# A change to a kernel

A Trainium2 kernel in Tile. Each change is traced through the code before it is run; then its result is given, and at the end why.

## The inputs

From the reference program:

~~~python
D_MODEL = 1024
BATCH = 1
SEQ = 1024
DEPTH = 1
NSA_HEADS = 8
NSA_KV_HEADS = 2
NSA_HEAD_DIM = 64
NSA_GROUP = NSA_HEADS // NSA_KV_HEADS
NSA_WIDTH = NSA_HEADS * NSA_HEAD_DIM
NSA_KV_WIDTH = NSA_KV_HEADS * NSA_HEAD_DIM
CMP_BLOCK = 32
CMP_STRIDE = 16
CMP_HIDDEN = 256
SEL_BLOCK = 64
N_SELECT = 8
WINDOW = 512
QUERY_BLOCK = 64
GDN_HEADS = 4
GDN_HEAD_DIM = 128
GDN_WIDTH = GDN_HEADS * GDN_HEAD_DIM
GDN_CONV = 4
GDN_CHUNK = 64
MIX_WIDTH = NSA_WIDTH + GDN_WIDTH
D_FF = 2816
FFN_CONV = 3
EPS = 1e-6
SPLIT_SIZES = (NSA_WIDTH, 6 * NSA_KV_WIDTH, 3 * NSA_HEADS, 3 * GDN_WIDTH, GDN_WIDTH, GDN_HEADS, GDN_HEADS)
IN_WIDTH = sum(SPLIT_SIZES)
SPLIT_POINTS = tuple(int(v) for v in np.cumsum(SPLIT_SIZES)[:-1])
kernel_name = "hymba_nsa_gdn_convffn"
_drawn_inputs = setup_inputs
def setup_inputs(seed: int = 0) -> dict:
    key = jax.random.key(seed)
    ks = jax.random.split(key, 24)
    L = DEPTH
    f32 = jnp.float32
    nrm = lambda k, shape, scale: jax.random.normal(k, shape, f32) * scale
    dt = jnp.exp(jax.random.uniform(ks[13], (L, GDN_HEADS), f32, np.log(1e-3), np.log(1e-1)))
    return {
        "x": nrm(ks[0], (BATCH, SEQ, D_MODEL), 1.0),
        "norm_mix": 1.0 + nrm(ks[1], (L, D_MODEL), 0.02),
        "w_in": nrm(ks[2], (L, D_MODEL, IN_WIDTH), D_MODEL ** -0.5),
        "cmp_pos_k": nrm(ks[3], (L, CMP_BLOCK, NSA_HEAD_DIM), 0.1),
        "cmp_pos_v": nrm(ks[4], (L, CMP_BLOCK, NSA_HEAD_DIM), 0.1),
        "cmp_k_w1": nrm(ks[5], (L, CMP_BLOCK * NSA_HEAD_DIM, CMP_HIDDEN), (CMP_BLOCK * NSA_HEAD_DIM) ** -0.5),
        "cmp_k_b1": nrm(ks[6], (L, CMP_HIDDEN), 0.01),
        "cmp_k_w2": nrm(ks[7], (L, CMP_HIDDEN, NSA_HEAD_DIM), CMP_HIDDEN ** -0.5),
        "cmp_v_w1": nrm(ks[8], (L, CMP_BLOCK * NSA_HEAD_DIM, CMP_HIDDEN), (CMP_BLOCK * NSA_HEAD_DIM) ** -0.5),
        "cmp_v_b1": nrm(ks[9], (L, CMP_HIDDEN), 0.01),
        "cmp_v_w2": nrm(ks[10], (L, CMP_HIDDEN, NSA_HEAD_DIM), CMP_HIDDEN ** -0.5),
        "nsa_norm": 1.0 + nrm(ks[11], (L, NSA_WIDTH), 0.02),
        "gdn_conv": nrm(ks[12], (L, GDN_CONV, 3 * GDN_WIDTH), GDN_CONV ** -0.5),
        "gdn_a_log": jnp.log(jax.random.uniform(ks[14], (L, GDN_HEADS), f32, 1.0, 16.0)),
        "gdn_dt_bias": dt + jnp.log(-jnp.expm1(-dt)),
        "gdn_norm": 1.0 + nrm(ks[15], (L, GDN_HEAD_DIM), 0.02),
        "w_out": nrm(ks[16], (L, MIX_WIDTH, D_MODEL), MIX_WIDTH ** -0.5),
        "norm_ffn": 1.0 + nrm(ks[17], (L, D_MODEL), 0.02),
        "ffn_up": nrm(ks[18], (L, D_MODEL, 2 * D_FF), D_MODEL ** -0.5),
        "ffn_conv": nrm(ks[19], (L, FFN_CONV, 2 * D_FF), FFN_CONV ** -0.5),
        "ffn_down": nrm(ks[20], (L, D_FF, D_MODEL), D_FF ** -0.5),
        "norm_final": 1.0 + nrm(ks[21], (D_MODEL,), 0.02),
    }
def setup_inputs(seed=0):
    import zlib
    import numpy as np
    out = dict(_drawn_inputs(seed))
    spreads = {}
    factors = {'cmp_pos_k': 2.844,
     'cmp_k_b1': 8.0,
     'cmp_v_b1': 5.808,
     'nsa_norm': 4.494,
     'gdn_norm': 8.0,
     'norm_ffn': 4.633,
     'norm_final': 2.748}
    for name, (base, spread) in spreads.items():
        noise = np.random.default_rng([zlib.crc32(name.encode()), seed]).standard_normal(out[name].shape)
        drawn = base * np.exp(spread * noise) if base else spread * noise
        out[name] = jnp.asarray(drawn.astype(out[name].dtype))
    for name, factor in factors.items():
        out[name] = (out[name] * factor).astype(out[name].dtype)
    return out
~~~

## The kernel

This version passes the check below. Parts that the changes do not touch are left out, as marked.

~~~python
from contextlib import ExitStack
import numpy as np
import concourse.bass as bass
import concourse.tile as tile
from concourse import mybir
from concourse._compat import with_exitstack
F32 = mybir.dt.float32
F32R = mybir.dt.float32r
AF = mybir.ActivationFunctionType
ALU = mybir.AluOpType
AX = mybir.AxisListType
PSUM = bass.MemoryType.PSUM
DRAM = bass.MemoryType.DRAM
P = 128
SEQ = 1024
NT = SEQ // P
DM = 1024
NK = DM // P
D_FF = 2816
NFF = D_FF // P
EPS = 1e-6
NEG = -1.0e30
V_NMIX, V_NNSA, V_NGDN, V_NFFN = 0, 8, 12, 13
V_GCONV = 21
V_FCONV = V_GCONV + 12 * 4
V_B1 = V_FCONV + 44 * 3
V_POS = V_B1 + 4
V_END = V_POS + 32
C_ID, C_U, C_CO, C_C0, C_C1, C_GM, C_DM, C_ZI = 0, 128, 256, 384, 512, 640, 704, 768
C_WM = 1024
C_CM = C_WM + 640
C_RV = C_CM + NT * 64
C_SK = C_RV + 1
C_SA = C_SK + 4 * 16
C_END = C_SA + 4 * 16
def shape_constants():
# ... lines 37 to 53 left out
    n = np.arange(64)
    for t in range(NT):
        q = t * P + i
        c[:, C_CM + t * 64:C_CM + (t + 1) * 64] = np.where(16 * n[None, :] + 31 <= q[:, None], 0.0, NEG)
    c[:, C_RV] = i >= 31
    j = np.arange(16)[None, :]
    for t in range(4, NT):
        cur = (2 * t + i // 64)[:, None]
        forced = (j == 0) | (j == cur) | (j == cur - 1)
# ... lines 63 to 66 left out
ORDER = (7, 6, 5, 4, 3, 2, 1, 0)
EARLY = 4
HALVES = ((1, (7, 6, 5, 4)), (0, (3, 2, 1, 0)))
class Ctx:
    pass
def interleave(gens, part=None):
    live = [[0, n, g] for g, n in gens]
    while live:
        e = min(live, key=lambda e: (e[0] + 0.5) / e[1])
        e[0] += 1
        if next(e[2], live) is live or (e[2] is part and e[0] >= e[1]):
            live.remove(e)
def bc(ap, axis, n):
    ap = ap.unsqueeze(axis)
    shape = list(ap.shape)
    shape[axis] = n
    return ap.broadcast_to(shape)
def split_weight(K, src, n=1024, low=None, pool=None, tags=("wh", "wl"), bufs=None, wr=None):
    nc = K.nc
    raw = (wr or K.wr).tile([P, n], F32, name="w_raw", tag="raw")
    nc.sync.dma_start(raw, src)
    pool, bufs = pool or K.wp, bufs or 2
    wh = pool.tile([P, n], F32R, name="w_h", tag=tags[0], bufs=bufs)
    nc.scalar.activation(wh, raw, AF.Copy)
    wl = pool.tile([P, n], F32R, name="w_l", tag=tags[1], bufs=bufs)
    (low or nc.gpsimd).tensor_tensor(out=wl, in0=raw, in1=wh.bitcast(F32), op=ALU.subtract)
    return wh, wl
def mm3(nc, out, terms):
    n = len(terms)
    for i, (ah, al, bh, bl) in enumerate(terms):
        nc.tensor.matmul(out, ah, bh, start=(i == 0), stop=False)
        nc.tensor.matmul(out, ah, bl, start=False, stop=False)
        nc.tensor.matmul(out, al, bh, start=False, stop=(i == n - 1))
def rsqrt_col(K, out, in_, n, scale, bias):
    nc = K.nc
    nc.vector.tensor_scalar(out=out, in0=in_, scalar1=scale, scalar2=bias, op0=ALU.mult, op1=ALU.add)
    nc.gpsimd.tensor_tensor(out=out, in0=out, in1=K.mhalf[:, 0:n], op=ALU.pow)
def norm_transpose(K, tiles, get_tile, put, pool, psum, tag, banks, xtile=None):
# ... lines 105 to 107 left out
    def transpose(k, j):
        if k not in ps:
            ps[k] = psum.tile([P, 512], F32, name="nt_ps", tag=tag)
        nc.tensor.transpose(ps[k][:, j * P:(j + 1) * P], xs[j][:, k * P:(k + 1) * P], K.ident)
    for i in tiles:
        j = i % 4
        xt = get_tile(i)
        xn = xtile(j) if xtile else pool.tile([P, DM], F32, name="nt_xn", tag="nt_xn", bufs=5)
        norm_tile(K, xt, xn, pool)
        xs[j] = xn
        for k in range(min(NK, banks)):
            transpose(k, j)
    for k in range(NK):
# ... lines 121 to 124 left out
def norm_tile(K, xt, xn, pool):
    nc = K.nc
    ss = pool.tile([P, 1], F32, name="nt_ss", tag="ss", bufs=4)
    nc.scalar.activation(xn, xt, AF.Square, accum_out=ss)
    rs = pool.tile([P, 1], F32, name="nt_rs", tag="rs", bufs=4)
    rsqrt_col(K, rs, ss, 1, 1.0 / DM, EPS)
    nc.vector.tensor_scalar(out=xn, in0=xt, scalar1=rs, scalar2=None, op0=ALU.mult)
def norm_one(K, xt, pool, psum, put):
    xn = pool.tile([P, DM], F32, name="nt_xn", tag="nt_xn", bufs=5)
    norm_tile(K, xt, xn, pool)
    for k0 in range(0, NK, 4):
        ps = psum.tile([P, 4, P], F32, name="nt_ps", tag="px")
        for k in range(4):
            K.nc.tensor.transpose(ps[:, k, :], xn[:, (k0 + k) * P:(k0 + k + 1) * P], K.ident)
        for k in range(4):
            put(k0 + k, ps[:, k, :])
def put_parts(K, h, l, ps, g):
    K.nc.scalar.activation(h, ps, AF.Copy, scale=g)
    K.nc.vector.scalar_tensor_tensor(out=l, in0=ps, scalar=g, in1=h.bitcast(F32), op0=ALU.mult, op1=ALU.subtract)
def proj_block(K, w, b):
    wh, wl = w
    ps = K.pp.tile([P, 512], F32, name="proj_ps", tag="proj")
    d = slice(b * 512, (b + 1) * 512)
    mm3(K.nc, ps, [(wh[:, k * P:(k + 1) * P], wl[:, k * P:(k + 1) * P], K.hH[:, k, d], K.hL[:, k, d])
                   for k in range(NK)])
    return ps
def gdn_gates(K, b):
# ... lines 152 to 154 left out
    t = lambda n, shape=(P, 4, 4): tp.tile(list(shape), F32, name=n, tag=n)
# ... lines 156 to 184 left out
    ps = K.pg.tile([P, 4, 16], F32, name="g_ps", tag="ga", bufs=1)
# ... lines 186 to 190 left out
    pt = K.pg.tile([16, P], F32, name="g_pt", tag="ga", bufs=1)
# ... lines 192 to 195 left out
def transposed(K, src):
    ps = K.pg.tile([P, 4, P], F32, name="tr_ps", tag="ga", bufs=1)
    for h in range(4):
        K.nc.tensor.transpose(ps[:, h, :], src[:, h, :], K.ident)
    return ps
def junk(K):
    return K.gt.tile([P, P], F32, name="junk", tag="junk")
def gdn_pre(K, p):
    nc = K.nc
    sts = []
    ug = K.gt.tile([P, 8, 64], F32, name="ug", tag="ug", bufs=1)
    nc.gpsimd.tensor_tensor(out=ug, in0=bc(K.gmask, 1, 8), in1=bc(K.g[:, 8 * p:8 * p + 8], 2, 64), op=ALU.mult)
    dps = K.pg.tile([P, 8, 64], F32, name="nd_ps", tag="ga", bufs=1)
    nc.tensor.matmul(dps, K.cst[:, C_CO - P:C_CO], ug, start=True, stop=True)
    nc.scalar.activation(ug, dps, AF.Exp)
    for t in (2 * p, 2 * p + 1):
        st = Ctx()
        sts.append(st)
        kq = K.gl.tile([P, 2, 4, P], F32, name="kq", tag="kq", bufs=4)
        nc.sync.dma_start(kq, K.d_kqv[:, 0:2, :, t * P:(t + 1) * P])
        sm = K.gs.tile([P, 8, 4], F32, name="sm", tag="sm", bufs=8)
        dt = ug[:, t % 2 * 4:t % 2 * 4 + 4]
        kk = K.pg.tile([P, 4, 2, 64], F32, name="kk_ps", tag="ga", bufs=1)
        B = K.gp.tile([P, 4, 64], F32, name="B", tag="B")
# ... lines 220 to 234 left out
        at = K.gp.tile([P, 4, 64], F32, name="at", tag="at", bufs=6)
# ... lines 236 to 243 left out
def gdn_scale(K, t, st):
# ... lines 245 to 248 left out
    vT = K.gl.tile([P, 4, P], F32, name="vT", tag="vT", bufs=1)
    nc.sync.dma_start(vT, K.d_kqv[:, 2, :, tok])
    gb = K.gl.tile([P, 4, P], F32, name="gb", tag="gb", bufs=1)
# ... lines 252 to 256 left out
    keg = K.gp.tile([P, 4, P], F32, name="keg", tag="keg", bufs=2)
    nc.vector.tensor_tensor(out=keg, in0=kp, in1=bc(K.eg[:, hs], 2, P), op=ALU.mult)
    kt = K.gp.tile([P, 4, P], F32, name="kt", tag="kt")
    nc.vector.tensor_tensor(out=kt, in0=kp, in1=bc(sm[:, 4, :], 2, P), op=ALU.mult)
    vp = transposed(K, vT)
    vv = K.gp.tile([P, 4, P], F32, name="vv", tag="vv")
    nc.vector.tensor_tensor(out=vv, in0=vp, in1=bc(sm[:, 3, :], 2, P), op=ALU.mult)
    wq = K.gp.tile([P, 4, 2 * P], F32, name="wq", tag="wq")
    nc.gpsimd.tensor_tensor(out=wq[:, :, 64:192], in0=st.kq[:, 1], in1=gb, op=ALU.mult)
    st.kt, st.wq, st.keg, st.vv = kt, wq, keg, vv
def gdn_blocks(K, p):
    nc = K.nc
    db, dz = K.d_blk[p % 2], K.d_z[p % 2]
    bb = K.gt.tile([P, 32, 32], F32, name="bb", tag="bb")
    nc.sync.dma_start(bb, bc(db.rearrange("t b h j i -> (t b h) j i"), 1, 4))
    z = K.gt.tile([P, 8, 32], F32, name="zb", tag="zb")
    nc.vector.tensor_copy(z, K.zinit)
    for j in range(31):
        na, n = min(8, j + 1), 31 - j
        tmp = K.gt.tile([P, 8, 32], F32, name="ztmp", tag="ztmp", bufs=1)
        nc.vector.tensor_tensor(out=tmp[:, 0:na, 0:n], in0=bc(z[:, 0:na, j], 2, n), in1=bc(bb[:, j, j + 1:32], 1, na),
# ... lines 278 to 281 left out
def gdn_solve(K, t, st):
# ... lines 283 to 291 left out
    qps = K.pg.tile([P, 4, 32], F32, name="q_ps", tag="gb", bufs=2)
# ... lines 293 to 298 left out
    xps = K.pg.tile([P, 4, 32], F32, name="x_ps", tag="gb", bufs=2)
# ... lines 300 to 306 left out
    ups = K.pg.tile([P, 4, P], F32, name="u_ps", tag="gb", bufs=2)
    for h in range(4):
        nc.tensor.matmul(ups[:, h, :], Z[:, h, :], vv[:, h, :], start=True, stop=True)
    wps = K.pg.tile([P, 4, P], F32, name="w_ps", tag="gb", bufs=2)
# ... lines 311 to 316 left out
def gdn_scan(K, t, st):
    nc = K.nc
    o = st.u
    o2 = K.ps.tile([P, 4, P], F32, name="o_ps", tag="so")
    ab = K.gt.tile([P, 4, 2, 64], F32, name="ab", tag="ab", bufs=1)
    nc.gpsimd.tensor_tensor(out=ab, in0=bc(st.at, 2, 2), in1=bc(K.cst[:, 0:P].rearrange("p (c i) -> p c i", c=2), 1, 4),
                            op=ALU.mult)
    vn = K.gt.tile([P, 4, P], F32, name="vn", tag="vn", bufs=1)
    for c in range(2):
        r = slice(64 * c, 64 * c + 64)
        ro = slice(64 - 64 * c, 128 - 64 * c)
        m = K.ps.tile([P, 4, P], F32, name="m_ps", tag="sm")
# ... lines 329 to 332 left out
        S = K.gt.tile([P, 4, P], F32, name="S", tag="S", bufs=2)
        nc.gpsimd.tensor_tensor(out=S, in0=K.S, in1=bc(K.egl[:, c, t * 4:(t + 1) * 4], 2, P), op=ALU.mult)
        s2 = K.ps.tile([P, 4, P], F32, name="s_ps", tag="ss")
# ... lines 336 to 338 left out
        K.S = S
# ... lines 340 to 343 left out
def gdn_out(K, t, st):
# ... lines 345 to 353 left out
    ps = K.pg.tile([P, 4, P], F32, name="ot_ps", tag="gb", bufs=2)
# ... lines 355 to 357 left out
    mx = K.gl.tile([P, 4, P], F32, name="zT", tag="zT", bufs=1)
# ... lines 359 to 364 left out
def conv_block(K, ct, b):
# ... lines 366 to 368 left out
    raw = K.scr.tile([P, 3 + 512], F32, name="cv_raw", tag="cv_raw")
    if b == 0:
        nc.gpsimd.memset(raw[:, 0:3], 0.0)
    else:
        nc.gpsimd.tensor_copy(raw[:, 0:3], K.tail[:, ct, :])
    nc.scalar.activation(raw[:, 3:], ps, AF.Copy)
    if b == 0:
        nc.gpsimd.tensor_copy(K.tail[:, ct, :], raw[:, 512:515])
    tap = lambda j: K.vec[:, V_GCONV + ct * 4 + j:V_GCONV + ct * 4 + j + 1]
    acc = K.scr.tile([P, 512], F32, name="cv_acc", tag="cv_acc")
    nc.scalar.activation(acc, ps, AF.Copy, scale=tap(3))
    for j in (2, 1, 0):
        nc.vector.scalar_tensor_tensor(out=acc, in0=raw[:, j:j + 512], scalar=tap(j), in1=acc,
                                       op0=ALU.mult, op1=ALU.add)
    th = K.scr.tile([P, 512], F32, name="cv_th", tag="cv_th")
# ... lines 384 to 386 left out
def value_block(K, tiles, ws, pool, psum):
    nc = K.nc
    for i in tiles:
        ps = psum.tile([P, 288], F32, name="vg_ps", tag="vg")
# ... lines 391 to 397 left out
        vs = pool.tile([P, 256], F32, name="vs", tag="vs")
# ... lines 399 to 401 left out
def value_weights(K, pool, j):
    nc = K.nc
    n = min(3, NK - 3 * j) * 288
    return split_weight(K, K.A["w_vg"][:, j * 864:j * 864 + n], n, nc.gpsimd if j else nc.vector, pool, ("vh", "vl"), 3, pool)
def z_tile(K, h):
    nc = K.nc
    w = split_weight(K, K.A["w_z"][h])
    for b in range(2):
        ps = proj_block(K, w, b)
        th = K.scr.tile([P, 512], F32, name="z_th", tag="cv_th")
        nc.scalar.activation(th, ps, AF.Tanh, scale=0.5)
        nc.vector.scalar_tensor_tensor(out=th, in0=th, scalar=1.0, in1=ps, op0=ALU.add, op1=ALU.mult)
        nc.sync.dma_start(K.d_z_act[:, h, b * 512:(b + 1) * 512], th)
def phase_in(K, ctx):
    nc, tc, A = K.nc, K.tc, K.A
    K.pp = ctx.enter_context(tc.tile_pool(name="pp", bufs=2, space=PSUM))
    hp = ctx.enter_context(tc.tile_pool(name="hT", bufs=1, side="right"))
    K.hH = hp.tile([P, NK, SEQ], F32R, name="hH")
    K.hL = hp.tile([P, NK, SEQ], F32R, name="hL")
    with ExitStack() as st:
        px = st.enter_context(tc.tile_pool(name="px", bufs=4, space=PSUM))
        pv = st.enter_context(tc.tile_pool(name="pv", bufs=2, space=PSUM))
        xp = st.enter_context(tc.tile_pool(name="xp", bufs=1, side="right"))
        def get_x(i):
            xt = xp.tile([P, DM], F32, name="xt", tag="xt", bufs=4)
            nc.sync.dma_start(xt, A["x"][i * P:(i + 1) * P, :])
            return xt
        vw = st.enter_context(tc.tile_pool(name="vw", bufs=3, side="right"))
        vsp = st.enter_context(tc.tile_pool(name="vs", bufs=2, side="right"))
# ... lines 431 to 441 left out
        wt = pv.tile([P, 288], F32, name="warm", tag="vg")
# ... lines 443 to 454 left out
    K.scr = scr.enter_context(tc.tile_pool(name="scr", bufs=2, side="right"))
    with ExitStack() as st:
        K.pg = st.enter_context(tc.tile_pool(name="pg", bufs=2, space=PSUM))
        K.ps = st.enter_context(tc.tile_pool(name="psc", bufs=1, space=PSUM))
        mk = lambda n, b: st.enter_context(tc.tile_pool(name=n, bufs=b, side="right"))
        K.gl, K.gp, K.gs, K.gt, gx = mk("gl", 2), mk("gp", 4), mk("gsm", 1), mk("gt", 1), mk("gx", 1)
        K.Zx = []
        for i in range(2):
            K.Zx.append(gx.tile([P, 4, P], F32, name=f"Zx{i}"))
        K.zt = gx.tile([P, 4, 32], F32, name="zt")
        K.qs = gx.tile([P, 4, 32], F32, name="qs")
        for tl in K.Zx + [K.qs]:
            nc.gpsimd.memset(tl, 0.0)
        K.tail = gx.tile([P, 12, 3], F32, name="tail")
        S = K.gt.tile([P, 4, P], F32, name="S", tag="S", bufs=2)
        nc.vector.memset(S, 0.0)
        K.S = S
# ... lines 472 to 479 left out
        for _ in range(4):
            next(fill)
        with tc.high_priority(offset=1200):
            sts = []
            pair = lambda p: [(K, t, sts[t]) for t in (2 * p, 2 * p + 1) if 0 <= t < NT]
            for p in range(-2, NT // 2):
                if p + 2 < NT // 2:
                    sts += gdn_pre(K, p + 2)
                    gdn_blocks(K, p + 2)
# ... lines 489 to 498 left out
    mk = lambda n, b, **kw: K.lctx.enter_context(tc.tile_pool(name=n, bufs=b, **kw))
    kp, vp, K.aq = mk("ks", 1), mk("vst", 1), mk("aq", 2)
    K.kst = [[kp.tile([P, SEQ], F32R, name=f"kst{w}{g}") for g in range(2)] for w in range(2)]
    K.vst = vp.tile([P, NT, 2, 2, P], F32R, name="vst")
    K.cat = vp.tile([P, C_END - C_WM], F32, name="cat")
    nc.sync.dma_start(K.cat, A["consts"][:, C_WM:])
    vr = scr.enter_context(tc.tile_pool(name="vraw", bufs=4, side="right"))
    for j in range(4):
        raw = vr.tile([P, 2, 2, 2, 64], F32, name="v_raw", tag="v_raw")
        nc.sync.dma_start(raw.rearrange("p t b g d -> p t (b g d)"), K.d_v[:, 2 * j:2 * j + 2, :])
        d = slice(2 * j, 2 * j + 2)
        nc.scalar.activation(K.vst[:, d, :, :, 0:64], raw, AF.Copy)
        nc.gpsimd.tensor_tensor(out=K.vst[:, d, :, :, 64:128], in0=raw, in1=K.vst[:, d, :, :, 0:64].bitcast(F32),
                                op=ALU.subtract)
    wk = scr.enter_context(tc.tile_pool(name="wk", bufs=2))
    for w in (1, 0):
        evac_k(K, w, split_weight(K, A["w_ks"][w], pool=wk))
    K.q0 = [query_parts(K, i) for i in ORDER[:2]]
    K.wo = out_weights(K, 0)
def interlaced(K, pool):
    blocks = [compress(K, which, pool) for which in range(2)]
    for step in "z0 z1 z2 z3 c0 q0 c0 c0 c1 q1 c1 c1 q2 q3".split():
        if step[0] == "z":
            z_tile(K, int(step[1]))
        elif step[0] == "q":
            evac_q(K, int(step[1]))
        else:
            next(blocks[int(step[1])], None)
        yield
def evac_q(K, c):
    nc = K.nc
    w = split_weight(K, K.A["w_q"][c])
    for b in range(2):
        ps = proj_block(K, w, b)
        qh = K.scr.tile([P, 512], F32R, name="q_h", tag="cv_th")
        nc.scalar.activation(qh, ps, AF.Copy, scale=0.125)
        ql = K.scr.tile([P, 512], F32R, name="q_l", tag="cv_acc")
        nc.vector.scalar_tensor_tensor(out=ql, in0=ps, scalar=0.125, in1=qh.bitcast(F32), op0=ALU.mult, op1=ALU.subtract)
        for n, q in enumerate((qh, ql)):
            nc.sync.dma_start(K.d_q[:, c, 4 * b:4 * b + 4, n, :], q.bitcast(F32).rearrange("p (t i) -> p t i", i=P))
def evac_k(K, which, w):
    nc = K.nc
    for b in range(2):
        ps = proj_block(K, w, b)
        for g in range(2):
            ks = K.kst[which][g][:, b * 512:(b + 1) * 512]
            src = ps[64 * g:64 * g + 64, :]
            nc.scalar.activation(ks[0:64], src, AF.Copy)
            nc.vector.tensor_tensor(out=ks[64:128], in0=src, in1=ks[0:64].bitcast(F32), op=ALU.subtract)
def compress(K, which, pool):
    nc, A = K.nc, K.A
    w = split_weight(K, A["w_kc"][which])
    T = pool.tile([P, 8, 130], F32, name="cmp_T", tag="cmp_T", bufs=1)
# ... lines 552 to 563 left out
    x = pool.tile([P, 2, P], F32, name="cmp_x", tag="cmp_x", bufs=1)
    bias = pool.tile([P, 2], F32, name="cmp_b", tag="cmp_b", bufs=1)
    th = pool.tile([P, 2, P], F32, name="cmp_t", tag="cmp_t", bufs=1)
    for j in range(2):
        yield
        hp = K.pp.tile([P, 129], F32, name="cmp_ps", tag="proj")
        for o in range(2):
            w1 = K.wr.tile([P, 8, P], F32, name="w1_raw", tag="raw")
# ... lines 572 to 583 left out
    w2 = pool.tile([P, 2, 64], F32, name="w2", tag="w2", bufs=1)
    nc.sync.dma_start(w2, A["w2"][which])
    if which == 0:
        kp = K.pp.tile([64, P], F32, name="kc_ps", tag="proj")
        for j in range(2):
            nc.tensor.matmul(kp, w2[:, j, :], x[:, j, :], start=(j == 0), stop=(j == 1))
        for h in range(2):
            src = kp[:, 64 * h:64 * h + 64]
            nc.scalar.activation(K.kc[0:64, h], src, AF.Copy, scale=0.5)
            nc.vector.scalar_tensor_tensor(out=K.kc[64:128, h], in0=src, scalar=0.5, in1=K.kc[0:64, h].bitcast(F32),
                                           op0=ALU.mult, op1=ALU.subtract)
    else:
        for h in range(2):
            vp = K.pp.tile([64, 64], F32, name="vc_ps", tag="proj")
# ... lines 598 to 602 left out
def query_parts(K, i):
    q = K.aq.tile([P, 2, 4, 2, P], F32R, name="qT", tag="qT")
    for par in range(2):
        for half in range(2):
            K.nc.sync.dma_start(q[64 * half:64 * half + 64, par].bitcast(F32), K.d_q[64 * par:64 * par + 64, :, i])
    return q
def select(K, i, g, q, U):
# ... lines 610 to 612 left out
    sums = K.asm.tile([P, 3, 4], F32, name="sums", tag="sums", bufs=3)
    nmax = K.asm.tile([P, 3, 4], F32, name="nmax", tag="nmax", bufs=3)
    fac = K.asm.tile([P, 3, 4], F32, name="fac", tag="fac", bufs=3)
# ... lines 616 to 618 left out
    sc = K.p_s.tile([P, 4, 64], F32, name="sc_ps", tag="s")
# ... lines 620 to 622 left out
    pc = K.ap.tile([P, 4, 64], F32, name="pc", tag="pc", bufs=3)
    cmask = K.cat[:, C_CM - C_WM + i * 64:C_CM - C_WM + (i + 1) * 64]
    for h in range(4):
        nm = nmax[:, 0, h:h + 1]
        nc.vector.tensor_tensor_reduce(out=pc[:, h, :], in0=sc[:, h, :], in1=cmask, op0=ALU.add, op1=ALU.min,
                                       scale=-1.0, scalar=-NEG, accum_out=nm)
        nc.scalar.activation(pc[:, h, :], pc[:, h, :], AF.Exp, scale=-1.0, bias=nm, accum_out=sums[:, 0, h:h + 1])
# ... lines 630 to 637 left out
    else:
        scale(nc.vector, fac[:, 0, :])
        imp = K.asm.tile([P, 65], F32, name="imp", tag="imp")
        nc.gpsimd.memset(imp[:, 0:1], 0.0)
        nc.vector.tensor_reduce(out=imp[:, 1:65], in_=pc.rearrange("p h n -> p n h"), axis=AX.X, op=ALU.add)
        s = K.asm.tile([P, 16], F32, name="score", tag="score")
# ... lines 644 to 648 left out
        m8 = K.asm.tile([P, 8], F32, name="m8", tag="m8")
        nc.vector.max(out=m8, in_=s)
        eq = K.asm.tile([P, 16], F32, name="eq", tag="eq")
        gt = K.asm.tile([P, 16], F32, name="gt", tag="gt")
        cnt = K.asm.tile([P, 16], F32, name="cnt", tag="cnt")
# ... lines 654 to 658 left out
        bm = K.asm.tile([P, 16], F32, name="bm", tag="bm", bufs=3)
# ... lines 660 to 665 left out
def scores(K, i, g, U):
# ... lines 667 to 670 left out
    def branch(which, lo, hi, h, parts):
# ... lines 672 to 675 left out
        if h % m == 0:
            shared[which] = (K.aps if which else K.ap).tile([P, full], F32, name=nm_, tag=nm_, bufs=(5, 7)[which])
# ... lines 678 to 683 left out
        while c0 < hi:
            c1 = min(hi, c0 + step)
            ps = K.p_s.tile([P, c1 - c0], F32, name="s_ps", tag="s")
            ks = K.kst[0 if which else 1][g]
            nc.tensor.matmul(ps, qH(h), ks[:, c0:c1], start=True, stop=False)
            nc.tensor.matmul(ps, qL(h), ks[:, c0:c1], start=False, stop=True)
            for (a, b, m) in parts:
                a, b = max(a, c0), min(b, c1)
                if a >= b:
                    continue
                o, ii, mm = p[:, a - lo:b - lo], ps[:, a - c0:b - c0], m(a, b)
                if len(mm.shape) == 3:
                    o = o.rearrange("p (j k) -> p j k", k=64)
                    ii = ii.rearrange("p (j k) -> p j k", k=64)
                nc.vector.tensor_tensor_reduce(out=o, in0=ii, in1=mm, op0=ALU.add, op1=ALU.min, scale=-1.0,
                                               scalar=(-NEG if first else nm), accum_out=nm)
                first = False
# ... lines 701 to 728 left out
def values(K, i, g, U):
    nc = K.nc
    pc, pw, pn, lo = U.pc, U.pw, U.pn, U.lo
    po = K.p_o.tile([P, 4, P], F32, name="po", tag="po")
# ... lines 733 to 737 left out
    for n, (src, v, kk) in enumerate(jobs):
        pt = K.p_t.tile([P, 4, P], F32, name="pt", tag="pt")
        for h in range(4):
            nc.tensor.transpose(pt[0:kk, h, :], src[h], K.ident)
        ph = K.apl.tile([P, 4, P], F32R, name="ph", tag="ph", bufs=3)
        pl = K.apl.tile([P, 4, P], F32R, name="pl", tag="pl", bufs=3)
# ... lines 744 to 748 left out
    if i < 4:
        lo_ = K.apl.tile([64, 4, P], F32, name="po_s", tag="po_s", bufs=1)
# ... lines 751 to 755 left out
    hh = K.apl.tile([64, 2, 4, P], F32, name="po_s", tag="po_s", bufs=1)
# ... lines 757 to 761 left out
def nsa_norm(K, i, o):
    nc = K.nc
    sq = K.an.tile([P, 4, P], F32, name="sq", tag="sq")
# ... lines 765 to 768 left out
    ps = K.p_s.tile([P, 1], F32, name="nrm_ps", tag="s")
    nc.tensor.matmul(ps, sq[:, 0], K.ones[:, 0:1], start=True, stop=True)
    r1 = K.an.tile([P, 1], F32, name="r1", tag="r1")
    rsqrt_col(K, r1, ps, 1, 1.0 / 512.0, EPS)
    dg = K.an.tile([P, P], F32, name="dg", tag="dg")
    nc.gpsimd.tensor_scalar(out=dg, in0=K.ident, scalar1=r1, scalar2=1.0, op0=ALU.mult, op1=ALU.mult)
    yield
    rp = K.p_s.tile([P, P], F32, name="rs_ps", tag="s")
    nc.tensor.matmul(rp, K.ones, dg, start=True, stop=True)
    rs = K.an.tile([P, P], F32, name="rs", tag="rs")
# ... lines 779 to 784 left out
def out_weights(K, n):
    return [split_weight(K, K.A["w_out"][n, kp]) for kp in (2, 3)]
def out_gdn(K):
    nc = K.nc
    for n in range(2):
        ws = out_weights(K, n) if n else K.wo
        for i in range(NT):
            mh = K.og.tile([P, 4, 2 * P], F32R, name="mg", tag="mg", bufs=2)
            nc.sync.dma_start(mh.bitcast(F32), K.d_mix[i])
            ps = K.p_t.tile([P, 512], F32, name="og_ps", tag="pt")
            mm3(nc, ps, [(mh[:, k, 0:P], mh[:, k, P:2 * P], ws[k // 2][0][:, (k % 2) * 512:(k % 2) * 512 + 512],
                          ws[k // 2][1][:, (k % 2) * 512:(k % 2) * 512 + 512]) for k in range(4)])
            y = K.og.tile([P, 512], F32, name="og", tag="og", bufs=2)
            nc.sync.dma_start(y, K.A["x"][i * P:(i + 1) * P, n * 512:n * 512 + 512])
            nc.vector.tensor_tensor(out=y, in0=ps, in1=y, op=ALU.add)
            nc.sync.dma_start(K.d_x1[i, :, n * 512:n * 512 + 512], y)
            yield
def out_nsa(K):
    nc = K.nc
    for i in ORDER[:EARLY]:
        tok = slice(i * P, (i + 1) * P)
        mh = K.og.tile([P, 4, 2 * P], F32R, name="mg", tag="mg", bufs=2)
        nc.scalar.activation(mh[:, :, 0:P], K.mix[:, :, tok], AF.Copy)
        nc.gpsimd.tensor_tensor(out=mh[:, :, P:2 * P], in0=K.mix[:, :, tok], in1=mh[:, :, 0:P].bitcast(F32), op=ALU.subtract)
        for n in range(2):
            ws = K.ws[n]
            ps = K.p_t.tile([P, 512], F32, name="og_ps", tag="pt")
            mm3(nc, ps, [(mh[:, k, 0:P], mh[:, k, P:2 * P], ws[k // 2][0][:, (k % 2) * 512:(k % 2) * 512 + 512],
                          ws[k // 2][1][:, (k % 2) * 512:(k % 2) * 512 + 512]) for k in range(4)])
            y = K.og.tile([P, 512], F32, name="og", tag="og", bufs=2)
            nc.sync.dma_start(y, K.d_x1[i, :, n * 512:n * 512 + 512])
            nc.vector.tensor_tensor(out=y, in0=ps, in1=y, op=ALU.add)
            nc.sync.dma_start(K.d_x1[i, :, n * 512:n * 512 + 512], y)
            yield
def phase_attend(K, ctx):
    nc, tc = K.nc, K.tc
    mk = lambda n, b, **kw: ctx.enter_context(tc.tile_pool(name=n, bufs=b, **kw))
# ... lines 822 to 828 left out
    for n in range(-3, 2 * NT + 1):
        todo = []
        if n + 3 < 2 * NT:
            U = Ctx()
            j, U.g = (n + 3) // 2, (n + 3) % 2
            U.i = ORDER[j]
            U.oT = K.an.tile([P, 4, P], F32, name="oT", tag="oT", bufs=3) if U.g == 0 else units[-1].oT
            units.append(U)
            todo.append((select(K, U.i, U.g, qs[j], U), 2))
        if 0 <= n + 1 < 2 * NT:
            U = units[n + 1]
            todo.append((scores(K, U.i, U.g, U), 12))
        if 0 <= n < 2 * NT:
            U = units[n]
            todo.append((values(K, U.i, U.g, U), 1 + min(5, U.i + 1) + U.i + 1))
        if norm is not None:
            todo.append((norm, 3))
            norm = None
        if n == 10:
            og = out_nsa(K)
        todo.append((og, (2 if n < 10 else 1) if n < 2 * NT else 20))
        interleave(todo, og)
        if n == 8:
            K.ws = [[split_weight(K, K.A["w_out"][0, kp]) for kp in range(2)],
                    [split_weight(K, K.A["w_out"][1, kp], pool=K.wn, tags=("oh", "ol"), bufs=2) for kp in range(2)]]
        j = (n + 4) // 2
        if j < NT and len(qs) <= j:
            qs.append(query_parts(K, ORDER[j]))
        if n >= 0 and n % 2:
            norm = nsa_norm(K, units[n].i, units[n].oT)
def phase_out(K):
    nc, tc, A = K.nc, K.tc, K.A
    with ExitStack() as st:
        xp = st.enter_context(tc.tile_pool(name="xo", bufs=2, side="right"))
        po = st.enter_context(tc.tile_pool(name="po4", bufs=4, space=PSUM))
        px = st.enter_context(tc.tile_pool(name="pn2", bufs=4, space=PSUM))
        ws = K.ws
        for b, tiles in HALVES:
            for i in tiles:
                tok = slice(i * P, (i + 1) * P)
                K.x1[i] = row_tile(K, i % 4)
                if i in ORDER[:EARLY]:
                    nc.sync.dma_start(K.x1[i], K.d_x1[i])
                    continue
                mh = xp.tile([P, 4, P], F32R, name="mh", tag="mh")
                ml = xp.tile([P, 4, P], F32R, name="ml", tag="ml")
# ... lines 875 to 878 left out
                xr = xp.tile([P, DM], F32, name="x_res", tag="x_res")
                nc.sync.dma_start(xr, K.d_x1[i])
                for n in range(2):
                    cs = slice(n * 512, n * 512 + 512)
                    ps = po.tile([P, 512], F32, name="out_ps", tag="out")
                    mm3(nc, ps, [(mh[:, k], ml[:, k], ws[n][k // 2][0][:, (k % 2) * 512:(k % 2) * 512 + 512],
                                  ws[n][k // 2][1][:, (k % 2) * 512:(k % 2) * 512 + 512]) for k in range(4)])
                    nc.vector.tensor_tensor(out=K.x1[i][:, cs], in0=ps, in1=xr[:, cs], op=ALU.add)
                nc.sync.dma_start(K.d_x1[i], K.x1[i])
            if b:
                norm_transpose(K, tiles, lambda j: K.x1[j],
# ... lines 890 to 892 left out
def row_tile(K, j):
    n = ("ga", "f_g", "f_u", "ga", "f_g", "f_u", "ga", "acc")[j]
    return K.fw.tile([P, 2 + SEQ], F32, name=n, tag=n, bufs={"ga": 3, "acc": 1}.get(n, 2))[:, 2:]
def norm_second(K):
    nc, tc = K.nc, K.tc
    K.T = [None] * 4
    for j in (1, 2, 0, 3):
        h3 = K.late_pools.enter_context(tc.tile_pool(name=f"h3{j}", bufs=1))
        K.T[j] = [tuple(h3.tile([P, 512], F32R, name=f"t{n}{j}{k}") for n in "hl") for k in range(4)]
    K.us = K.late_pools.enter_context(tc.tile_pool(name="us", bufs=4, side="right"))
    st = ExitStack()
    sp = st.enter_context(tc.tile_pool(name="sums", bufs=1, side="right"))
    px = st.enter_context(tc.tile_pool(name="pn3", bufs=4, space=PSUM))
    b12, s1 = [None] * 4, [None] * 4
    scr = lambda n, bufs: sp.tile([P, 512], F32, name=n, tag=n, bufs=bufs)
    def split(j, k, src):
        h, l = K.T[j][k]
        nc.scalar.activation(h, src, AF.Copy)
        (nc.vector if j == 1 else nc.gpsimd).tensor_tensor(out=l, in0=src, in1=h.bitcast(F32), op=ALU.subtract)
    def add(out, x, j, k, op0, op1):
        nc.vector.tensor_tensor(out=out, in0=x, in1=K.D[j][k][0].bitcast(F32), op=op0)
        nc.vector.tensor_tensor(out=out, in0=out, in1=K.D[j][k][1].bitcast(F32), op=op1)
    def put(k, ps):
        g = K.vec[:, V_NFFN + k:V_NFFN + k + 1]
        if k < 4:
            put_parts(K, *K.T[3][k], ps, g)
            b12[k] = scr("b12", 4)
            nc.scalar.activation(b12[k], ps, AF.Copy, scale=g)
            return
        k -= 4
        put_parts(K, *K.D[2][k], ps, g)
        s2 = s1[k] = scr("s1", 4)
        nc.vector.scalar_tensor_tensor(out=s2, in0=ps, scalar=g, in1=b12[k], op0=ALU.mult, op1=ALU.subtract)
    norm_transpose(K, HALVES[1][1], lambda j: K.x1[j], put, K.fw, px, "px", 4, lambda j: row_tile(K, 4 + j))
    def late():
        for k in range(4):
            split(2, k, s1[k])
            add(b12[k], b12[k], 0, k, ALU.subtract, ALU.subtract)
            split(0, k, b12[k])
            add(s1[k], s1[k], 0, k, ALU.add, ALU.add)
            split(1, k, s1[k])
        st.close()
    def late3(gps):
        for k in range(4):
            w = row_tile(K, 0)[:, 0:512]
            src = [t.bitcast(F32) for t in (K.D[1][k][0], *K.T[1][k], K.D[1][k][1])]
            nc.vector.tensor_tensor(out=w, in0=src[0], in1=src[1], op=ALU.subtract)
            nc.gpsimd.tensor_tensor(out=w, in0=w, in1=src[2], op=ALU.subtract)
            nc.vector.tensor_tensor(out=w, in0=w, in1=src[3], op=ALU.add)
            with tc.issue_after(gps.ins):
                split(3, k, w)
    K.late, K.late3 = late, late3
def mm_more(nc, out, terms, first):
    n = len(terms)
    mm = lambda a, b, start, stop: nc.tensor.matmul(out, a, b, start=start, stop=stop, skip_group_check=not first)
    for i, (ah, al, bh, bl) in enumerate(terms):
        mm(ah, bh, first and i == 0, False)
        mm(ah, bl, False, False)
        mm(al, bh, False, i == n - 1)
def phase_up(K, ctx):
    nc, tc, A = K.nc, K.tc, K.A
    fw, fp = K.fw, K.fp
    t0, t1 = (slice(2 + 512 * b, 514 + 512 * b) for b, _ in HALVES)
    def load(pool, src):
        w = pool.tile([P, DM], F32, name="w_raw", tag="raw", bufs=2)
        nc.sync.dma_start(w, src)
        return w
    def split(src, eng, n=1024):
        h = K.us.tile([P, n], F32R, name="op_h", tag="oh")
        nc.scalar.activation(h, src, AF.Copy)
        l = K.us.tile([P, n], F32R, name="op_l", tag="ol")
        K.last_split = eng.tensor_tensor(out=l, in0=src, in1=h.bitcast(F32), op=ALU.subtract)
        return [(h[:, c:c + 512], l[:, c:c + 512]) for c in range(0, n, 512)]
    D, T = K.D, K.T
    def product(ps, a, b, first=True):
        mm_more(nc, ps, [(a[0][:, k * P:(k + 1) * P], a[1][:, k * P:(k + 1) * P], *b[k]) for k in range(4)], first)
    bank = lambda n: fp.tile([P, 512], F32, name="up_ps", tag=n, bufs=2)
    def comb(out, x, y, op):
        nc.vector.tensor_tensor(out=out, in0=x, in1=y, op=op)
    def copy(out, ps):
        nc.scalar.activation(out, ps, AF.Copy)
    def rows():
        fg, fu = (fw.tile([P, 2 + SEQ], F32, name=n, tag=n, bufs=2) for n in ("f_g", "f_u"))
        nc.gpsimd.memset(fg[:, 0:2], 0.0)
        nc.gpsimd.memset(fu[:, 0:2], 0.0)
        return fg, fu
    def plain(f):
        rg, ru = load(K.wr, A["w_up"][f]), load(K.wr, A["w_up"][NFF + f])
        fg, fu = rows()
        with tc.issue_after(K.gate.ins):
            o = split(rg, nc.gpsimd) + split(ru, nc.gpsimd)
        halves = (t0, (D[0], D[1])), (t1, (T[3], D[2]))
        for dst, c in halves[::-1] if f else halves:
            for out, n in ((fg, 0), (fu, 2)):
                ps = bank("xz"[n // 2])
                product(ps, o[n], c[0])
                product(ps, o[n + 1], c[1], False)
                copy(out[:, dst], ps)
            if f and dst is t1:
                K.late3(K.last_split)
        if f == 0:
            K.late()
        return fg, fu
    def prepare(f):
        rg, ru = load(K.wr, A["w_up"][f]), load(K.fw2, A["w_up"][NFF + f])
        a11, a12, a21, a22 = rg[:, 0:512], rg[:, 512:], ru[:, 0:512], ru[:, 512:]
        o1 = split(rg, nc.gpsimd)
        ss = K.fw2.tile([P, DM], F32, name="ss", tag="ss", bufs=1)
        s2, s3 = ss[:, 0:512], ss[:, 512:]
        comb(s3, a11, a21, ALU.subtract)
        comb(a21, a21, a22, ALU.add)
        comb(s2, a21, a11, ALU.subtract)
        o2 = split(ss, nc.vector)
        o3 = split(ru, nc.vector)
        comb(a12, a12, s2, ALU.subtract)
        o4 = split(a12, nc.vector, 512)
        return (*o1, *o2, *o3, *o4)
    def seven(f, o):
        fg, fu = rows()
        x = bank("x")
        product(x, o[0], D[0])
        copy(fg[:, t0], x)
        z = bank("z")
        product(z, o[1], D[1])
        comb(fg[:, t0], z, fg[:, t0], ALU.add)
        product(x, o[2], T[1], False)
        copy(fu[:, t0], x)
        yield
        z = bank("z")
        product(z, o[3], T[2])
        copy(fu[:, t1], z)
        product(x, o[4], T[0], False)
        comb(fu[:, t1], x, fu[:, t1], ALU.add)
        product(z, o[5], T[3], False)
        comb(fu[:, t0], z, fu[:, t0], ALU.add)
        product(x, o[6], D[2], False)
        copy(fg[:, t1], x)
        yield fg, fu
    def convolve(f, fg, fu):
        ga = row_tile(K, 0)
        acc = row_tile(K, 7)
        for ct, raw, a in ((f, fg, ga), (NFF + f, fu, acc)):
            tap = lambda j: K.vec[:, V_FCONV + ct * 3 + j:V_FCONV + ct * 3 + j + 1]
            nc.scalar.activation(a, raw[:, 2:], AF.Copy, scale=tap(2))
            for j in (1, 0):
                nc.vector.scalar_tensor_tensor(out=a, in0=raw[:, j:j + SEQ], scalar=tap(j), in1=a,
                                               op0=ALU.mult, op1=ALU.add)
            if a is ga:
                nc.scalar.activation(a, a, AF.Silu)
        nc.vector.tensor_tensor(out=ga, in0=ga, in1=acc, op=ALU.mult)
        return ga
    def put_away(j, g0, g1):
        a11, a21, a12, a22 = g0[:, 0:512], g0[:, 512:], g1[:, 0:512], g1[:, 512:]
        s2, s3, s4 = (K.fw2.tile([P, 512], F32, name=n, tag=n, bufs=1) for n in ("so2", "so3", "so4"))
        comb(s3, a11, a21, ALU.subtract)
        comb(a21, a21, a22, ALU.add)
        comb(s2, a21, a11, ALU.subtract)
        comb(s4, a12, s2, ALU.subtract)
        for n, a in enumerate((a11, a12, s2, s3, a21, a22, s4)):
            nc.sync.dma_start(K.d_a[n][:, j], a)
    held = []
    def done(f, r):
        held.append(convolve(f, *r))
        if f % 2:
            put_away(f // 2, *held)
            held.clear()
    for f in range(2):
        r = plain(f)
        if f == 0:
            K.fw2 = K.late_pools.enter_context(tc.tile_pool(name="fw2", bufs=1))
        else:
            ops = prepare(2)
        done(f, r)
    for f in range(2, NFF):
        g = seven(f, ops)
        next(g)
        if f + 1 < NFF:
            ops = prepare(f + 1)
        done(f, next(g))
def phase_down(K, ctx, out):
    nc, tc, A = K.nc, K.tc, K.A
    mk = lambda n, b=1, **kw: ctx.enter_context(tc.tile_pool(name=n, bufs=b, reuse_waits="tile", **kw))
    NJ = NFF // 2
    sps = [mk(f"ds{j}") for j in range(3)]
    xr = mk("dx").tile([P, NT * DM + P], F32, name="x1")[:, 0:NT * DM].rearrange("p (i c) -> p i c", i=NT)
    pairs = [slice(j, min(j + 2, NJ)) for j in range(0, NJ, 2)]
    b11, b21, b12, b22 = quarters = [{} for _ in range(4)]
    sizes = [(q, js) for q in range(4) for js in pairs]
    sizes.insert(8, sizes.pop(11))
    for n, (q, js) in enumerate(sizes):
        if n in (0, 4, 9, 13, 17):
            bp = mk(f"db{n}")
        quarters[q][js.start] = bp.tile([P, js.stop - js.start, 512], F32, name=f"b{q}_{js.start}")
    ap = mk("da", 3, side="right")
    wd = A["w_down"].rearrange("(j r) p c -> r p j c", r=2)
    b = [[(t, js, wd[r][:, js, 512 * c:512 * c + 512]) for js in pairs]
         for t, r, c in ((b11, 0, 0), (b21, 1, 0), (b12, 0, 1), (b22, 1, 1))]
    queue = b[0] + b[1] + [x for p in zip(b[2], b[3]) for x in p]
    def fetch(n):
        for t, js, src in queue[:n]:
            nc.sync.dma_start(t[js.start], src)
        del queue[:n]
    def parts(n, b, js):
        m = js.stop - js.start
        raw = K.wr.tile([P, 2, 512], F32, name="a_raw", tag="raw")[:, 0:m]
        nc.sync.dma_start(raw, K.d_a[n][:, js])
        sps.append(sps.pop(0))
        s = sps[-1].tile([P, 4, 2, 512], F32R, name="d_op", tag="d_op")
        ah, al, bh, bl = (s[:, i, 0:m] for i in range(4))
        nc.scalar.activation(ah, raw, AF.Copy)
        nc.gpsimd.tensor_tensor(out=al, in0=raw, in1=ah.bitcast(F32), op=ALU.subtract)
        nc.scalar.activation(bh, b[js.start], AF.Copy)
        nc.vector.tensor_tensor(out=bl, in0=b[js.start], in1=bh.bitcast(F32), op=ALU.subtract)
        return m, ah, al, bh, bl
    def mm(ps, i, o, first, js):
        m, ah, al, bh, bl = o
        t = slice(i * P, (i + 1) * P)
        one = lambda a, b, start, stop: nc.tensor.matmul(ps, a, b, start=start, stop=stop, skip_group_check=not first)
        for j in range(m):
            one(ah[:, j, t], bh[:, j], first and js is pairs[0] and j == 0, False)
            one(ah[:, j, t], bl[:, j], False, False)
            one(al[:, j, t], bh[:, j], False, js is pairs[-1] and j == m - 1)
    def comb(o, x, y, op, js):
        nc.vector.tensor_tensor(out=o[js.start], in0=x[js.start], in1=y[js.start], op=op)
    def product(n, b, ps, first, before=None):
        for js in pairs:
            if before:
                before(js)
            o = parts(n, b, js)
            fetch(min(n + 1, 2))
            for i in range(4):
                mm(ps[i // 2][:, i % 2], i, o, first, js)
    def add(ps, r, c):
        for h in range(2):
            x = xr[:, 4 * r + 2 * h:4 * r + 2 * h + 2, 512 * c:512 * c + 512]
            nc.vector.tensor_tensor(out=x, in0=x, in1=ps[h], op=ALU.add)
    pxx = ctx.enter_context(tc.tile_pool(name="pdx", bufs=1, space=PSUM, side="right", reuse_waits="tile"))
    X = [pxx.tile([P, 2, 512], F32, name="dn_ps", tag=f"dx{i}") for i in range(2)]
    fetch(3)
    product(0, b11, X, True)
    for i in range(NT):
        nc.sync.dma_start(xr[:, i], K.d_x1[i])
    add(X, 0, 0)
    K.up_psum.close()
    pzz = ctx.enter_context(tc.tile_pool(name="pdz", bufs=1, space=PSUM, reuse_waits="tile"))
    bankz = lambda: [pzz.tile([P, 2, 512], F32, name="dn_ps", tag=f"dz{i}") for i in range(2)]
    Z = bankz()
    product(1, b21, Z, True)
    add(Z, 0, 0)
    def sums(js):
        comb(b12, b22, b12, ALU.subtract, js)
        comb(b11, b12, b11, ALU.add, js)
    product(2, b11, X, False, sums)
    add(X, 1, 0)
    Z = bankz()
    product(3, b12, Z, True)
    add(Z, 1, 1)
    product(4, b12, X, False, lambda js: comb(b12, b22, b11, ALU.subtract, js))
    add(X, 1, 1)
    product(5, b11, Z, False, lambda js: comb(b11, b21, b11, ALU.subtract, js))
    add(Z, 1, 0)
    nf = ap.tile([P, DM], F32, name="nf", bufs=1)
    nc.sync.dma_start(nf, A["norm_final"].broadcast_to([P, DM]))
    sc = ctx.enter_context(tc.tile_pool(name="fin", bufs=4, side="right"))
    def finish(i):
        sq = ap.tile([P, DM], F32, name="sq", tag="sq", bufs=2)
        ss = sc.tile([P, 1], F32, name="ss", tag="ss")
        rs = sc.tile([P, 1], F32, name="rs", tag="rs")
        x = xr[:, i]
        nc.scalar.activation(sq, x, AF.Square, accum_out=ss)
        rsqrt_col(K, rs, ss, 1, 1.0 / DM, EPS)
        nc.vector.scalar_tensor_tensor(out=x, in0=x, scalar=rs, in1=nf, op0=ALU.mult, op1=ALU.mult)
        nc.sync.dma_start(out[i * P:(i + 1) * P, :], x)
    tail = []
    for js in pairs:
        o = parts(6, b22, js)
        if js in pairs[-2:]:
            tail.append((o, js))
            continue
        for i in range(4):
            mm(X[i // 2][:, i % 2], i, o, False, js)
    for i in range(4, NT):
        finish(i)
    for i in range(4):
        for o, js in tail:
            mm(X[i // 2][:, i % 2], i, o, False, js)
        x = xr[:, i, 512:1024]
        nc.vector.tensor_tensor(out=x, in0=x, in1=X[i // 2][:, i % 2], op=ALU.add)
        finish(i)
def load_constants(K):
    nc, A = K.nc, K.A
    nc.sync.dma_start(K.cst, A["consts"][:, P:C_WM])
    nc.sync.dma_start(K.hv, A["headvec"].broadcast_to([P, 8]))
    nc.vector.tensor_scalar(out=K.ngdn, in0=K.vec[:, V_NGDN:V_NGDN + 1], scalar1=0.5, scalar2=None, op0=ALU.mult)
def open_common(K, ctx):
    nc, tc, A = K.nc, K.tc, K.A
    fp = ctx.enter_context(tc.tile_pool(name="vec", bufs=1))
    K.wr = ctx.enter_context(tc.tile_pool(name="wr", bufs=2, side="right"))
    ep = ctx.enter_context(tc.tile_pool(name="early", bufs=1, side="right"))
    cp = K.lctx.enter_context(tc.tile_pool(name="const", bufs=1))
    K.cst = cp.tile([P, C_WM - P], F32, name="cst")
    K.vec = fp.tile([P, V_END], F32, name="vec")
    K.hv = cp.tile([P, 8], F32, name="hv")
    K.ident = ep.tile([P, P], F32, name="ident")
    K.gmask = K.cst[:, C_GM - P:C_GM - P + 64]
    K.dmask = K.cst[:, C_DM - P:C_DM - P + 64]
    K.zinit = K.cst[:, C_ZI - P:C_ZI - P + 256].rearrange("p (a i) -> p a i", a=8)
    K.mhalf = fp.tile([P, 8], F32, name="mhalf")
    nc.vector.memset(K.mhalf, -0.5)
    K.phalf = cp.tile([P, 8], F32, name="phalf")
    nc.vector.memset(K.phalf, 0.5)
    K.ngdn = cp.tile([P, 1], F32, name="ngdn")
    K.G = cp.tile([P, NT, 32], F32, name="G")
    K.sig = cp.tile([P, NT, 28], F32, name="sig")
    for n in ("g", "eg", "egd"):
        setattr(K, n, cp.tile([P, 32], F32, name=n))
    K.kc = cp.tile([P, 2, 64], F32R, name="kc")
    K.vc = cp.tile([64, 2, P], F32R, name="vc")
    K.ones = ep.tile([P, P], F32, name="ones")
    nc.vector.memset(K.ones, 1.0)
    K.egl = cp.tile([P, 2, 32], F32, name="egl")
    dp = ctx.enter_context(tc.tile_pool(name="dram", bufs=1, space=DRAM))
    K.d_kqv = dp.tile([P, 3, 4, SEQ], F32, name="d_kqv")
    K.d_q = dp.tile([P, 4, NT, 2, P], F32, name="d_q")
    K.d_z_act = dp.tile([P, 4, SEQ], F32, name="d_z_act")
    K.d_mix = dp.tile([NT, P, 4, 2 * P], F32, name="d_mix")
    K.d_x1 = dp.tile([NT, P, DM], F32, name="d_x1")
    K.d_a = [dp.tile([P, NFF // 2, 512], F32, name=f"d_a{i}") for i in range(7)]
    K.d_v = dp.tile([P, NT, 256], F32, name="d_v")
    K.d_eg = dp.tile([32, P], F32, name="d_eg")
    K.d_blk = [dp.tile([2, 4, 4, 32, 32], F32, name=f"d_blk{i}") for i in range(2)]
    K.d_z = [dp.tile([2, 4, 4, 32, 32], F32, name=f"d_z{i}") for i in range(2)]
@with_exitstack
def tile_hymba(ctx: ExitStack, tc: tile.TileContext, A, out):
    K = Ctx()
    K.nc, K.tc, K.A = tc.nc, tc, A
    with ExitStack() as mix:
        with ExitStack() as K.lctx:
            open_common(K, ctx)
            K.wp = mix.enter_context(tc.tile_pool(name="wp", bufs=2, side="right"))
            with ExitStack() as st:
                phase_in(K, st)
            ma = mix.enter_context(tc.tile_pool(name="mixa", bufs=1, side="right"))
            K.mix = ma.tile([P, 4, SEQ], F32, name="mix")
            K.wn = mix.enter_context(tc.tile_pool(name="wn", bufs=2, side="right"))
            with ExitStack() as st:
                phase_attend(K, st)
        K.late_pools = ctx.enter_context(ExitStack())
        mk = lambda n: K.late_pools.enter_context(tc.tile_pool(name=n, bufs=1))
        h2, K.fw = [mk(f"h2{j}") for j in range(3)], mk("fw")
        K.x1 = [None] * NT
        K.D = [[(h2[j].tile([P, 512], F32R, name=f"dh{j}{k}"), h2[j].tile([P, 512], F32R, name=f"dl{j}{k}"))
                for k in range(4)] for j in range(3)]
        phase_out(K)
    K.up_psum = ctx.enter_context(ExitStack())
    K.fp = K.up_psum.enter_context(tc.tile_pool(name="fup", bufs=1, space=PSUM))
    norm_second(K)
    phase_up(K, ctx)
    K.late_pools.close()
    phase_down(K, ctx, out)
def lay_out(inp):
    f = lambda n: np.asarray(inp[n])
    out = {}
    out["x"] = f("x").reshape(SEQ, DM)
    w = f("w_in")[0].reshape(NK, P, 3360).transpose(1, 0, 2)
    cols = lambda c0, n: w[:, :, c0:c0 + n]
# ... lines 1259 to 1283 left out
    out["w_up"] = f("ffn_up")[0].reshape(NK, P, 44, P).transpose(2, 1, 0, 3).reshape(44, P, NK * P)
    out["w_down"] = f("ffn_down")[0].reshape(NFF, P, DM)
    out["norm_final"] = f("norm_final").reshape(1, DM)
    out["headvec"] = np.concatenate([f("gdn_a_log")[0], f("gdn_dt_bias")[0]]).reshape(1, 8)
    out["consts"] = shape_constants()
    return {k: np.ascontiguousarray(a) for k, a in out.items()}
_OUTS = [((SEQ, DM), "float32")]
def kernel(**inputs):
# ... lines 1292 to 1294 left out
    arrays, A = {}, {}
    for name, a in lay_out(inputs).items():
        arrays[f"in_{name}_dram"] = a
        A[name] = nc.dram_tensor(f"in_{name}_dram", a.shape, mybir.dt.from_np(a.dtype), kind="ExternalInput").ap()
    out = nc.dram_tensor("out_0_dram", (SEQ, DM), F32, kind="ExternalOutput").ap()
    with tile.TileContext(nc, schedule_with_timeline_sim=True) as tc:
        tile_hymba(tc, A, out)
    r = _run(nc, [arrays], core_ids=[0])
    return r.results[0]["out_0_dram"].reshape(1, SEQ, DM)
~~~

## The check

Each version is built for the chip and then run in the instruction-level simulator with its race detector on. The run must end, and the outputs must be finite and agree with the reference within bounds. A version can fail by a data race, a semaphore race, a deadlock, NaN or inf, wrong values, a read of memory that it has not written, or a refusal by the build. The simulator fills memory that was never written with NaN and refuses most reads of bytes that still belong to an earlier tile. Tile gives a tile its slot at its first write; tiles of one tag take their slots in the order in which the code first writes them, while other ready work may be reordered; a deadlock over slots is found when the kernel is built.

## Change 1, to the kernel above

~~~diff
--- before.py
+++ after.py
@@ -1087,15 +1087,16 @@
     wd = A["w_down"].rearrange("(j r) p c -> r p j c", r=2)
     b = [[(t, js, wd[r][:, js, 512 * c:512 * c + 512]) for js in pairs]
          for t, r, c in ((b11, 0, 0), (b21, 1, 0), (b12, 0, 1), (b22, 1, 1))]
-    queue = b[0] + b[1] + [x for p in zip(b[2], b[3]) for x in p]
+    queue = [(t[js.start], src) for t, js, src in b[0] + b[1]] + [(xr[:, i], K.d_x1[i]) for i in range(NT)]
+    queue += [(t[js.start], src) for p in zip(b[2], b[3]) for t, js, src in p]
     def fetch(n):
-        for t, js, src in queue[:n]:
-            nc.sync.dma_start(t[js.start], src)
+        for dst, src in queue[:n]:
+            nc.sync.dma_start(dst, src)
         del queue[:n]
     def parts(n, b, js):
         m = js.stop - js.start
         raw = K.wr.tile([P, 2, 512], F32, name="a_raw", tag="raw")[:, 0:m]
-        nc.sync.dma_start(raw, K.d_a[n][:, js])
+        K.raw_load = nc.sync.dma_start(raw, K.d_a[n][:, js])
         sps.append(sps.pop(0))
         s = sps[-1].tile([P, 4, 2, 512], F32R, name="d_op", tag="d_op")
         ah, al, bh, bl = (s[:, i, 0:m] for i in range(4))
@@ -1119,7 +1120,8 @@
             if before:
                 before(js)
             o = parts(n, b, js)
-            fetch(min(n + 1, 2))
+            with tc.issue_after(K.raw_load.ins):
+                fetch(2)
             for i in range(4):
                 mm(ps[i // 2][:, i % 2], i, o, first, js)
     def add(ps, r, c):
@@ -1128,10 +1130,8 @@
             nc.vector.tensor_tensor(out=x, in0=x, in1=ps[h], op=ALU.add)
     pxx = ctx.enter_context(tc.tile_pool(name="pdx", bufs=1, space=PSUM, side="right", reuse_waits="tile"))
     X = [pxx.tile([P, 2, 512], F32, name="dn_ps", tag=f"dx{i}") for i in range(2)]
-    fetch(3)
+    fetch(4)
     product(0, b11, X, True)
-    for i in range(NT):
-        nc.sync.dma_start(xr[:, i], K.d_x1[i])
     add(X, 0, 0)
     K.up_psum.close()
     pzz = ctx.enter_context(tc.tile_pool(name="pdz", bufs=1, space=PSUM, reuse_waits="tile"))
@@ -1152,7 +1152,8 @@
     product(5, b11, Z, False, lambda js: comb(b11, b21, b11, ALU.subtract, js))
     add(Z, 1, 0)
     nf = ap.tile([P, DM], F32, name="nf", bufs=1)
-    nc.sync.dma_start(nf, A["norm_final"].broadcast_to([P, DM]))
+    with tc.issue_after(K.raw_load.ins):
+        nc.sync.dma_start(nf, A["norm_final"].broadcast_to([P, DM]))
     sc = ctx.enter_context(tc.tile_pool(name="fin", bufs=4, side="right"))
     def finish(i):
         sq = ap.tile([P, DM], F32, name="sq", tag="sq", bufs=2)
~~~

### Trace

**Step 1. The hunks, all in `phase_down`.**
- Hunk 1a: `queue` now holds (dst, src) pairs. The eight loads `xr[:, i] <- K.d_x1[i]` move into it, between the b11/b21 loads and the b12/b22 loads. Touches SBUF tiles `b{q}_{js}`, `x1` (`xr`) and DRAM `d_x1`.
- Hunk 1b: `fetch` unpacks `dst, src`.
- Hunk 1c: the DMA into `a_raw` (pool `wr`, tag `raw`) is kept as `K.raw_load`.
- Hunk 2: `fetch(min(n + 1, 2))` becomes `fetch(2)` under `tc.issue_after(K.raw_load.ins)`.
- Hunk 3: `fetch(3)` becomes `fetch(4)`; the loop that loaded `xr` before `add(X, 0, 0)` is removed.
- Hunk 4: the `nf` load goes under `issue_after(K.raw_load.ins)`.

**Step 2. Sizes and the new queue.** `NFF = 22`, `NJ = 11`, so `pairs` has six slices with starts 0, 2, 4, 6, 8, 10, the last of length 1. Each `b[q]` has 6 entries. The new queue has 32 entries:
- 0 to 5: b11 at starts 0 to 10
- 6 to 11: b21
- 12 to 19: `xr[:, 0]` to `xr[:, 7]`
- 20 to 31: b12[0], b22[0], b12[2], b22[2], up to b12[10], b22[10]

`t[js.start]` is now looked up when the queue is built. Do the tiles exist by then? The `for n, (q, js) in enumerate(sizes)` loop fills `quarters` above that line, so every key is present.

**Step 3. Product 0 and b11.** `fetch(4)` issues entries 0 to 3. In each trip `parts` reads `b[js.start]` first, then `fetch(2)` runs.
- Trip 0 reads b11[0] (entry 0), then fetches 4, 5.
- Trip 1 reads entry 1, fetches 6, 7.
- Trip 2 fetches 8, 9; trip 3 fetches 10, 11.
- Trip 4 reads b11[8] (entry 4, issued in trip 0), fetches 12, 13.
- Trip 5 reads b11[10] (entry 5), fetches 14, 15.

After product 0 the count is 4 + 12 = 16 entries: all of b11, all of b21, and `xr[:, 0]` to `xr[:, 3]`. Each b11 load is traced ahead of its reader.

**Step 4. The first read of `xr`.** The removed loop wrote all eight rows before `add(X, 0, 0)`. Which rows does that call read? `x = xr[:, 4 * r + 2 * h:4 * r + 2 * h + 2, 512 * c:512 * c + 512]` with r = 0, c = 0 gives rows 0:2 for h = 0 and 2:4 for h = 1, columns 0:512. These are entries 12 to 15, the last issued in trip 5 of product 0. The margin is zero, and it holds: row 3 is entry 15, the sixteenth, and 16 were fetched. The loads precede the add in program order, so Tile tracks a read after write.

**Step 5. Product 1.** `product(1, b21, Z, True)` reads b21, all issued by trip 3 of product 0. Its fetches:
- trip 0: 16, 17 (`xr` rows 4, 5)
- trip 1: 18, 19 (rows 6, 7)
- trip 2: 20, 21 (b12[0], b22[0])
- trip 3: 22, 23 (start 2)
- trip 4: 24, 25 (start 4)
- trip 5: 26, 27 (start 6)

Could a late load overwrite a sum already in `xr`? `add(X, 0, 0)` and `add(Z, 0, 0)` touch rows 0 to 3 only; the late loads write rows 4 to 7. Rows 4 to 7 are first read in `add(X, 1, 0)`, after product 2, long after trip 1 here. No row is loaded twice, since `del queue[:n]` drops each entry.

**Step 6. Product 2, where `sums(js)` runs before the fetch.** `before(js)` reads b22, b12 and b11 at `js.start`, ahead of that trip's `fetch(2)`. Four entries remain: 28 to 31.
- Trip 0: `sums` reads start 0 (entries 20, 21); then fetches 28, 29 (start 8).
- Trip 1: reads start 2 (22, 23); fetches 30, 31 (start 10). The queue is empty.
- Trips 2 and 3 read starts 4 and 6 (24 to 27).
- Trip 4 reads start 8, issued in trip 0.
- Trip 5 reads start 10, issued in trip 1.

No in-place `comb(b12, b22, b12, ...)` is traced before the load of its own tile. Later `fetch(2)` calls slice an empty list, so the `issue_after` block traces nothing in products 3 to 5.

**Step 7. The source `d_x1`.** It is a tile of the DRAM pool. `out_nsa` writes the rows in `ORDER[:EARLY]` last, and `phase_out` writes the others with `nc.sync.dma_start(K.d_x1[i], K.x1[i])`. Both come before `phase_down`, and no printed line in `phase_down` writes `d_x1`. Rows 0 to 3 are now read a few trips earlier and rows 4 to 7 later, with the same bytes. The Trainium skill, DMA: Bandwidth & Descriptors, warns that sharing a queue does not order two DMAs; the order here comes from the tile's tracked dependency, not from the sync queue.

**Step 8. Can the new edges close a cycle?** Each edge runs from `raw_load` of trip k to DMAs traced after it on the sync engine. It points forward in program order and needs no semaphore.
- `raw_load` of trip k needs a `raw` slot (`wr`, bufs 2), freed when `ah` and `al` of trip k−2 have read it. Those need a `d_op` slot from three rotating pools, freed by the matmuls of trip k−5. Those matmuls need b tiles fetched behind still earlier raw loads. Every link points to an earlier trip.
- The fetched DMAs write first into pools `dx` and `db0` to `db17`. Each tile there has its own name and bufs 1, so none waits for a sibling's slot. The pools open after `K.late_pools.close()`, and their reuse waits fall on `phase_up` work.
- Does that work need a sync DMA stuck behind them? The stores of `put_away` into `d_a` are traced earlier, and `raw_load` itself reads `d_a`. An `xr` load that waits for old tenants waits only on earlier-traced instructions.
- PSUM `pdz` opens after `K.up_psum.close()`; that order is unchanged.

No wait points forward, so no cycle is found.

**Step 9. `nf`, the new name, and space.** `K.raw_load` is set in `parts`, which runs before its first use in `product`. At the `nf` load it is the last raw load of product 5. The `.ins` attribute is taken from a builder's return value, as with `K.gate.ins` and `gps.ins`; whether a DMA's return carries it is not printed, and the Trainium skill does not say. `dma_start` does return an instruction object. `nf` is read in `finish`, traced after its load. No tile, shape or pool is added, and all DMAs stay fp32 to fp32 on sync, so no space sum is needed.

**Step 10. Weighing.** No certain fault is found. The riskiest new access is `add(X, 0, 0)` reading `xr` rows 0 to 3. It is closed by `fetch(4)` plus six `fetch(2)` calls, which reach entry 15, row 3, in the last trip of product 0. The second tight place, `sums` at starts 8 and 10, is closed by the fetches in trips 0 and 1 of product 2. A small risk remains of a scheduling deadlock or a builder objection to the new edges, neither supported by a printed line. The forecast is a pass.

Verdict before the run: it passes the check (chance of passing: 90 in 100).

### Result

The version passed the check. It also gave the right result on a Trainium2 chip.

## Why change 1 passed

A near version read memory that it had not written, or went out of bounds:

~~~text
RuntimeError: Attempt to read data for sbuf tensor x1_12412 (id: 1759) accessed memory that's potentially conflicting with
  - qT_8051 (line 604, id: 1201)
  - f_u_12136 (line 975, id: 1738)
  - ga_12366 (line 895, id: 1754)
~~~

From that version to this one:

~~~diff
--- before.py
+++ after.py
@@ -1131,5 +1131,5 @@
     pxx = ctx.enter_context(tc.tile_pool(name="pdx", bufs=1, space=PSUM, side="right", reuse_waits="tile"))
     X = [pxx.tile([P, 2, 512], F32, name="dn_ps", tag=f"dx{i}") for i in range(2)]
-    fetch(3)
+    fetch(4)
     product(0, b11, X, True)
     add(X, 0, 0)
~~~

The tight place is the first read of `xr`. The change removes the loop that loaded all eight rows before `add(X, 0, 0)` and puts those loads into `queue` as entries 12 to 19, behind six b11 and six b21 loads. `add(X, 0, 0)` reads rows 0:2 for h = 0 and rows 2:4 for h = 1, so entries 12 to 15 must be traced before it. Product 0 has six trips of `fetch(2)`, which makes 12 entries. `fetch(4)` brings the count to 16, exactly through entry 15, `xr[:, 3]`.

The rule is Tile's dependency tracking: it orders a read behind a write only if the write is traced first. Otherwise the load is placed after the read.

The near version had `fetch(3)`: 3 + 12 = 15 entries, 0 to 14. The load of `xr[:, 3]` slipped to trip 0 of product 1, after the add. The message names `x1_12412`, the tile behind `xr`, read while its bytes still belonged to `qT_8051`, `f_u_12136` and `ga_12366`. It names no instruction; by the count, row 3 is the only row of `xr` read before its load, and its first reader is the h = 1 add of `add(X, 0, 0)`. On a chip (not run), that add would use stale bytes, and the late load would then overwrite the sum.

In the original kernel `fetch(3)` was safe because the loop `nc.sync.dma_start(xr[:, i], K.d_x1[i])` stood before the add.

The trace in hindsight. Step 4 decided it: 4 + 12 = 16 entries reach row 3 with zero margin, and the near version confirms that one fewer fails.

Step 8's count is true: "freed by the matmuls of trip k−5". That is only the trip k−2 allocation's wait if the rotation is three deep, and it is: (k−2) − 3 = k−5, so that number stands. Step 6's "nothing in products 3 to 5" is true as well. So is step 8's "needs no semaphore": `tc.issue_after` adds an ordering edge without synchronization between instructions on one engine, though no printed line of the kernel shows this. 

Step 9 left open whether a DMA's return carries `.ins`. The pass settles that, and the doubt about a scheduling deadlock.

To carry over. When loads move from a fixed place into a prefetch queue that is drained a few entries per trip, number the entries and count how many are issued before each first reader. Include readers outside the loop, such as an accumulate that follows it.
